# Final RMSNorm tail reworked: per-token-tile statistics, an early overflow-flag load and the tail placed inside an If/Else on the Scalar and Vector engines

A Trainium2 kernel in raw Bass, reviewed for correctness before it was run.

## The reference

~~~python
import jax, jax.numpy as jnp
from jax import lax
import numpy as np
D_MODEL = 1024
BATCH = 1
SEQ = 256
DEPTH = 2
CHUNK = 64
Q_BLOCK = 128
CONV_WIDTH = 1024
CONV_GROUPS = 16
CONV_K = 3
MLA_HEADS = 16
QK_NOPE = 64
QK_ROPE = 32
V_DIM = 64
Q_LORA = 256
KV_LORA = 128
ROPE_THETA = 10000.0
N_BRANCH = 2
D_FF_DENSE = 2816
N_EXPERTS = 8
TOP_K = 2
D_FF_EXPERT = 1792
N_DENSE = (DEPTH + 1) // 2
N_MOE = DEPTH // 2
EPS = 1e-6
IN_SIZES = (CONV_WIDTH, CONV_WIDTH, CONV_WIDTH, Q_LORA, KV_LORA + QK_ROPE, N_BRANCH * D_MODEL)
IN_COLS = sum(IN_SIZES)
kernel_name = "hybrid_shortconv_mla_moe_trunk"
def rmsnorm(x, g):
    xf = x.astype(jnp.float32)
    inv = lax.rsqrt(jnp.mean(xf * xf, axis=-1, keepdims=True) + EPS)
    return (xf * inv).astype(x.dtype) * g
def rope_tables(positions):
    inv_freq = ROPE_THETA ** (-jnp.arange(0, QK_ROPE, 2, dtype=jnp.float32) / QK_ROPE)
    ang = positions.astype(jnp.float32)[..., None] * inv_freq
    return jnp.cos(ang), jnp.sin(ang)
def apply_rope(t, cos, sin):
    t1, t2 = jnp.split(t, 2, axis=-1)
    cos = cos.astype(t.dtype)
    sin = sin.astype(t.dtype)
    return jnp.concatenate([t1 * cos - t2 * sin, t1 * sin + t2 * cos], axis=-1)
def short_conv_mixer(gate_b, gate_c, u, conv_w, w_out):
    z = gate_c * u
    z = lax.conv_general_dilated(
        z, conv_w.astype(z.dtype), window_strides=(1,), padding=[(CONV_K - 1, 0)],
        dimension_numbers=("NWC", "WIO", "NWC"), feature_group_count=CONV_WIDTH)
    return (gate_b * z) @ w_out
def chunk_causal_attention(q_nope, q_rope, k_nope, k_rope, v):
    B, S, H, _ = q_nope.shape
    n_blk = S // Q_BLOCK
    scale = (QK_NOPE + QK_ROPE) ** -0.5
    k_chunk = jnp.arange(S) // CHUNK
    def to_blocks(t):
        return jnp.moveaxis(t.reshape((B, n_blk, Q_BLOCK) + t.shape[2:]), 1, 0)
    def one_block(args):
        blk, qn, qr = args
        s = (jnp.einsum("bqhd,bkhd->bhqk", qn, k_nope).astype(jnp.float32)
             + jnp.einsum("bqhr,bkr->bhqk", qr, k_rope).astype(jnp.float32)) * scale
        q_chunk = (blk * Q_BLOCK + jnp.arange(Q_BLOCK)) // CHUNK
        mask = k_chunk[None, :] <= q_chunk[:, None]
        s = jnp.where(mask[None, None], s, -jnp.inf)
        p = jax.nn.softmax(s, axis=-1).astype(v.dtype)
        return jnp.einsum("bhqk,bkhd->bqhd", p, v)
    o = lax.map(one_block, (jnp.arange(n_blk), to_blocks(q_nope), to_blocks(q_rope)))
    return jnp.moveaxis(o, 0, 1).reshape(B, S, H, V_DIM)
def mla_mixer(c_q, c_kv_full, cos, sin, g_q, g_kv, w_uq, w_ukv, w_o):
    B, S, _ = c_q.shape
    c_q = rmsnorm(c_q, g_q)
    q = (c_q @ w_uq).reshape(B, S, MLA_HEADS, QK_NOPE + QK_ROPE)
    q_nope = q[..., :QK_NOPE]
    q_rope = apply_rope(q[..., QK_NOPE:], cos[:, :, None, :], sin[:, :, None, :])
    c_kv = rmsnorm(c_kv_full[..., :KV_LORA], g_kv)
    k_rope = apply_rope(c_kv_full[..., KV_LORA:], cos, sin)
    kv = (c_kv @ w_ukv).reshape(B, S, MLA_HEADS, QK_NOPE + V_DIM)
    k_nope = kv[..., :QK_NOPE]
    v = kv[..., QK_NOPE:]
    o = chunk_causal_attention(q_nope, q_rope, k_nope, k_rope, v)
    return o.reshape(B, S, MLA_HEADS * V_DIM) @ w_o
def swiglu(t, w_gate, w_up, w_down):
    return (jax.nn.silu(t @ w_gate) * (t @ w_up)) @ w_down
def moe_swiglu(x, w_router, w_gate, w_up, w_down):
    B, S, D = x.shape
    t = x.reshape(B * S, D)
    logits = (t @ w_router).astype(jnp.float32)
    top_vals, top_idx = lax.top_k(logits, TOP_K)
    top_w = jax.nn.softmax(top_vals, axis=-1)
    gates = jnp.sum(jax.nn.one_hot(top_idx, N_EXPERTS, dtype=jnp.float32) * top_w[..., None], axis=1)
    out = jnp.zeros_like(t)
    for e in range(N_EXPERTS):
        out = out + gates[:, e:e + 1].astype(t.dtype) * swiglu(t, w_gate[e], w_up[e], w_down[e])
    return out.reshape(B, S, D)
def setup_inputs(seed: int = 0) -> dict:
    key = jax.random.key(seed)
    ks = jax.random.split(key, 32)
    def nrm(k, shape, fan_in):
        return jax.random.normal(k, shape, jnp.float32) * (fan_in ** -0.5)
    def gain(k, shape):
        return 1.0 + 0.05 * jax.random.normal(k, shape, jnp.float32)
    x = jax.random.normal(ks[0], (BATCH, SEQ, D_MODEL), jnp.float32)
    offset = jax.random.randint(ks[1], (BATCH,), 0, 64, dtype=jnp.int32) * CHUNK
    positions = offset[:, None] + jnp.arange(SEQ, dtype=jnp.int32)[None, :]
    H = MLA_HEADS
    return {
        "x": x,
        "positions": positions,
        "norm_mix": gain(ks[2], (DEPTH, D_MODEL)),
        "w_in": nrm(ks[3], (DEPTH, D_MODEL, IN_COLS), D_MODEL),
        "b_gate": 0.02 * jax.random.normal(ks[4], (DEPTH, N_BRANCH * D_MODEL), jnp.float32),
        "conv_w": nrm(ks[5], (DEPTH, CONV_K, 1, CONV_WIDTH), CONV_K),
        "w_conv_out": nrm(ks[6], (DEPTH, CONV_WIDTH, D_MODEL), CONV_WIDTH),
        "norm_q": gain(ks[7], (DEPTH, Q_LORA)),
        "norm_kv": gain(ks[8], (DEPTH, KV_LORA)),
        "w_uq": nrm(ks[9], (DEPTH, Q_LORA, H * (QK_NOPE + QK_ROPE)), Q_LORA),
        "w_ukv": nrm(ks[10], (DEPTH, KV_LORA, H * (QK_NOPE + V_DIM)), KV_LORA),
        "w_attn_out": nrm(ks[11], (DEPTH, H * V_DIM, D_MODEL), H * V_DIM),
        "w_mix_out": nrm(ks[12], (DEPTH, D_MODEL, D_MODEL), D_MODEL),
        "norm_ffn": gain(ks[13], (DEPTH, D_MODEL)),
        "dense_w_gate": nrm(ks[14], (N_DENSE, D_MODEL, D_FF_DENSE), D_MODEL),
        "dense_w_up": nrm(ks[15], (N_DENSE, D_MODEL, D_FF_DENSE), D_MODEL),
        "dense_w_down": nrm(ks[16], (N_DENSE, D_FF_DENSE, D_MODEL), D_FF_DENSE),
        "router_w": nrm(ks[17], (N_MOE, D_MODEL, N_EXPERTS), D_MODEL),
        "moe_w_gate": nrm(ks[18], (N_MOE, N_EXPERTS, D_MODEL, D_FF_EXPERT), D_MODEL),
        "moe_w_up": nrm(ks[19], (N_MOE, N_EXPERTS, D_MODEL, D_FF_EXPERT), D_MODEL),
        "moe_w_down": nrm(ks[20], (N_MOE, N_EXPERTS, D_FF_EXPERT, D_MODEL), D_FF_EXPERT),
        "norm_final": gain(ks[21], (D_MODEL,)),
    }
def reference(x, positions, norm_mix, w_in, b_gate, conv_w, w_conv_out, norm_q, norm_kv,
              w_uq, w_ukv, w_attn_out, w_mix_out, norm_ffn, dense_w_gate, dense_w_up,
              dense_w_down, router_w, moe_w_gate, moe_w_up, moe_w_down, norm_final):
    cos, sin = rope_tables(positions)
    split_at = [int(v) for v in np.cumsum(IN_SIZES)[:-1]]
    h = x
    for layer in range(DEPTH):
        xn = rmsnorm(h, norm_mix[layer])
        proj = xn @ w_in[layer]
        gate_b, gate_c, u, c_q, c_kv_full, gate_logits = jnp.split(proj, split_at, axis=-1)
        y_a = short_conv_mixer(gate_b, gate_c, u, conv_w[layer], w_conv_out[layer])
        y_b = mla_mixer(c_q, c_kv_full, cos, sin, norm_q[layer], norm_kv[layer],
                        w_uq[layer], w_ukv[layer], w_attn_out[layer])
        g_a, g_b = jnp.split(jax.nn.sigmoid(gate_logits + b_gate[layer]), N_BRANCH, axis=-1)
        h = h + (g_a * y_a + g_b * y_b) @ w_mix_out[layer]
        xn = rmsnorm(h, norm_ffn[layer])
        i = layer // 2
        if layer % 2 == 0:
            f = swiglu(xn, dense_w_gate[i], dense_w_up[i], dense_w_down[i])
        else:
            f = moe_swiglu(xn, router_w[i], moe_w_gate[i], moe_w_up[i], moe_w_down[i])
        h = h + f
    return rmsnorm(h, norm_final)
_drawn_inputs = setup_inputs
def setup_inputs(seed=0):
    import zlib
    import numpy as np
    out = dict(_drawn_inputs(seed))
    spreads = {}
    factors = {'norm_q': 2.828, 'norm_kv': 3.466}
    for name, (base, spread) in spreads.items():
        noise = np.random.default_rng([zlib.crc32(name.encode()), seed]).standard_normal(out[name].shape)
        drawn = base * np.exp(spread * noise) if base else spread * noise
        out[name] = __import__('jax').numpy.asarray(drawn.astype(out[name].dtype))
    for name, factor in factors.items():
        out[name] = (out[name] * factor).astype(out[name].dtype)
    return out
~~~

## The kernel before

This version passed the check below.

Parts that the change does not touch are left out, as marked.

~~~python
from contextlib import ExitStack
import concourse.bass as bass
import numpy as np
from concourse import mybir
F32 = mybir.dt.float32
F32R = mybir.dt.float32r
I32 = mybir.dt.int32
U32 = mybir.dt.uint32
ACT = mybir.ActivationFunctionType
ALU = mybir.AluOpType
AX = mybir.AxisListType.X
ds = bass.ds
P = 128
D = 1024
KC = D // P
S = 256
NT = S // P
DEPTH = 2
CHUNK = 64
CONV_K = 3
HEADS, NOPE, ROPE, VD = 16, 64, 32, 64
QK = NOPE + ROPE
RH = ROPE // 2
Q_LORA, KV_LORA = 256, 128
LAT = Q_LORA + KV_LORA + ROPE
LC = (Q_LORA + KV_LORA) // P
F_DENSE, F_EXPERT, EXPERTS = 2816, 1792, 8
EPS = 1e-6
THETA = 10000.0
SCALE = float(QK) ** -0.5
MASKED = -1e30
NB = 512
HB = 256
HC = HB // P
SLOT = 2048
G_CHUNKS = ((0, 3), (3, 3), (6, 2))
COL_B, COL_C, COL_U, COL_LAT, COL_G = 0, D, 2 * D, 3 * D, 3 * D + LAT
BLK_LAT, BLK_CU, BLK_B, BLK_GATE0, BLK_UQ, BLK_UKV, BLK_CONV, BLK_GATE, BLK_CONV1, BLK_ATT, BLK_MIX, MIXER = (
    0, 1, 5, 7, 8, 9, 10, 11, 14, 15, 17, 19)
DENSE = F_DENSE // HB
MIX = (0, MIXER + DENSE)
FFN = (MIXER, 2 * MIXER + DENSE)
SLAB_SIZES = tuple(n * NB for _, n in G_CHUNKS)
LAT_SIZES = tuple(n * LAT for _, n in G_CHUNKS)
UQ_SIZES = (2 * NB,) * 3
UKV_SIZES = (2 * NB, NB, NB)
FFN_SIZES = (SLOT,) * 3
# ... lines 48 to 60 left out
GRANULE_AHEAD = {6 * g + s: (BLK_GATE + g + 1, j) for g in range(2) for s, j in ((2, 0), (4, 1), (6, 2))}
# ... lines 62 to 64 left out
GATE_BLK = (BLK_GATE0, BLK_GATE, BLK_GATE + 1, BLK_GATE + 2)
GATE_PAIR = (PAIR_GATE0, PAIR_GATE, PAIR_GATE + 1, PAIR_GATE + 2)
GATE_SLOTS = 6
HALF = F_EXPERT // 2
HN, HK = HALF // 2, HALF // P
FIRST_KEY = 4096.0
GU_N = 2 * KC
STEPS = 2 * EXPERTS
ROUNDS = 2
RAW_SLOTS, W_SLOTS, SLOT_W = 12, 8, 1024
GRANULES = [(r, k, n) for r in range(ROUNDS) for k in range(STEPS + 1) for n in range(GU_N + HK)
            if (k < STEPS if n < GU_N else k > 0)]
SEQ = {g: i for i, g in enumerate(GRANULES)}
PER_ROUND = len(GRANULES) // ROUNDS
def granule_width(n):
    return HALF if n < GU_N else D
PAIRS_E = EXPERTS // 2
SMALL = P // 2
# ... lines 83 to 86 left out
SPLITS = []
for i in range(0, len(GRANULES), 2):
    SPLITS += [(i, 2)] if granule_width(GRANULES[i][2]) == granule_width(GRANULES[i + 1][2]) else [(i, 1), (i + 1, 1)]
SPLIT_OF = {i + x: m for m, (i, n) in enumerate(SPLITS) for x in range(n)}
def slot_history(slots):
    return [i - slots if i >= slots else None for i in range(len(GRANULES))]
H_SLOTS = (2, 3, 4, 5)
def h_slots_read(r, slots):
    return SPLIT_OF[max(i for i in range(PER_ROUND * r, PER_ROUND * (r + 1)) if (i + RAW_SLOTS // 2) % RAW_SLOTS in slots)] + 1
RAW_BEFORE, W_BEFORE = slot_history(RAW_SLOTS), slot_history(W_SLOTS)
BETWEEN = {(STEPS - 1, 20): ("hidden", STEPS - 1, 0)}
# ... lines 98 to 110 left out
BETWEEN_ORDER = [BETWEEN[at] for at in sorted(BETWEEN)]
TURN = {what: i for i, what in enumerate(BETWEEN_ORDER)}
def build_trunk(nc, x, positions, norm_mix, w_in, b_gate, conv_w, w_conv_out, norm_q, norm_kv, w_uq, w_ukv,
# ... lines 114 to 116 left out
    with ctx:
# ... lines 118 to 131 left out
        def sem(name):
            return ctx.enter_context(nc.semaphore(name))
# ... lines 134 to 148 left out
        COL_LAT_GAIN, COL_NORM = DEPTH * CONV_K * KC, DEPTH * (CONV_K * KC + LC)
        NCOL = COL_NORM + 2 * DEPTH * KC
# ... lines 151 to 210 left out
        bank = [ctx.enter_context(nc.psum_tensor(f"bank{i}", [P, NB], F32)) for i in range(8)]
        B_QK, B_S, B_PT, B_O = 4, 5, 6, 7
        B_T = 4
        T_FIRST, T_MIXER1 = (0, 1, 2, 3, 6, 7, 0, 1), (6, 7, 6, 7)
        B_LAT, B_LT = 4, 6
# ... lines 216 to 242 left out
        e_raw_in = [sem(f"e_raw_in{s}") for s in range(RAW_SLOTS)]
        e_hi_made, e_lo_made, e_used, e_silu_made, e_hid_made, e_hid_tr, e_hT_hi_made, e_hT_lo_made = (sem(n) for n in (
            "e_hi_made", "e_lo_made", "e_used", "e_silu_made", "e_hid_made", "e_hid_tr", "e_hT_hi_made", "e_hT_lo_made"))
        logits_made, lmax_made, lexp_made, rw_scaled, hT_act, hT_dve, ones_made, angle_made, sines_made = (sem(n) for n in (
            "logits_made", "lmax_made", "lexp_made", "rw_scaled", "hT_act", "hT_dve", "ones_made", "angle_made", "sines_made"))
        weighed, squared, var_made, weighted, scaled_act, scaled_dve, h_hi_made, h_lo_made, first_columns, order_made, gates_made, gate_tr, gate_in, e_fold_made, e_folded = (sem(n) for n in (
            "weighed", "squared", "var_made", "weighted", "scaled_act", "scaled_dve", "h_hi_made", "h_lo_made", "first_columns", "order_made", "gates_made", "gate_tr", "gate_in", "e_fold_made", "e_folded"))
        down_made, dve_link, pool_link, stored = (sem(n) for n in ("down_made", "dve_link", "pool_link", "stored"))
        B_GU, B_HT = 4, 6
        B_X, B_Y, B_GATE, B_UP = (2, 3), (0, 1), (4, 5), (6, 7)
        B_XHI, B_XLO = (4, 5, 6, 7), (2, 3, 0, 1)
        B_BACK = (4, 5, 6, 7)
        BACK_ORDER = (0, 2, 1, 3)
        OUTS = 1 + PAIRS
        def by_dve(pair, t):
            return pair == PAIR_GATE0 or pair >= PAIR_GATE or (t == 0 and PAIR_UKV <= pair < PAIR_CONV)
        def wait_read(eng, L, pair, t):
            mine = [by_dve(p, t) == by_dve(pair, t) for p in range(PAIRS)]
            eng.wait_ge((dve_out if by_dve(pair, t) else act_out)[t], sum(mine) * L + sum(mine[:pair + 1]))
        def wait_residual(eng, N):
            if N == 0:
                for u in range(2):
                    eng.wait_ge(h_in[u], 16)
            elif N % 2:
                for t in range(NT):
                    wait_read(eng, N // 2, PAIRS - 1, t)
            else:
                eng.wait_ge(h_new, (4, 4 + 4 * PAIRS_E)[N // 2 - 1])
        def tap_col(L, n, c):
            at_col = (L * CONV_K + n) * KC + c
# ... lines 273 to 276 left out
        FIRST = [(c, j, c - c0) for j, (c0, n) in enumerate(G_CHUNKS) for c in range(c0, c0 + n)]
        LAST_OF = {c0 + n - 1: j for j, (c0, n) in enumerate(G_CHUNKS)}
        def norm_gain_col(N, c):
# ... lines 280 to 282 left out
            return cols[:, at_col:at_col + 1]
        def wait_out(eng, L, pair, t):
            if pair == PAIR_UKV and t == 1:
                pair, t = pair + 1, 0
            if t == 0:
                eng.wait_ge(out_made, OUTS * L + 1 + pair + 1)
            else:
                b, j = ((BLK_CU + pair, 2) if pair < PAIR_UQ else (BLK_UQ, pair - PAIR_UQ) if pair < PAIR_UKV else
                        (BLK_UKV, pair - PAIR_UKV - 1) if pair < PAIR_CONV else (BLK_CONV + pair - PAIR_CONV, 2))
                eng.wait_ge(used[j], MIX[L] + b + 1)
        def wait_pair_free(eng, L, pair, t):
            if pair >= 2:
                wait_read(eng, L, pair - 2, t)
        def raw_of(i, n=1):
            at_slot = (i + RAW_SLOTS // 2) % RAW_SLOTS
# ... lines 298 to 313 left out
        def small_both(p):
            return slice(P + 2 * P * (p % 2), 2 * P + 2 * P * (p % 2))
        def wait_x_read(eng, r, what):
            kind, n, q = what
            if kind == "hidden":
                eng.wait_ge(e_hT_lo_made, 2 * (STEPS * r + n) + q + 1)
            elif kind == "tokens_hi":
                eng.wait_ge(x_hi_in, 4 * (EXPERTS // 2 * r + n) + q + 1)
            elif kind == "tokens_lo":
                eng.wait_ge(x_lo_in, 4 * (EXPERTS // 2 * r + n) + q + 1)
            elif kind == "sel":
                eng.wait_ge(selT_in, EXPERTS // 2 * r + n + 1)
            elif kind == "gate":
                eng.wait_ge(gate_in, PAIRS_E * r + n + 1)
            else:
                eng.wait_ge(h_new, 4 + 4 * (PAIRS_E * r + n) + q + 1)
        def second_round(eng, round_of, after=None):
            eng.wait_ge(flag_made, 1)
            over = eng.value_load(flag[0:1, 0:1], min_val=0, max_val=1)
            with eng.If(over > 0):
                round_of(1)
                if after is not None:
                    after()
        block = ctx.enter_context(nc.Block())
        @block.sync
        def _(sp):
            loaded_reg = sp.alloc_register("loaded")
            def load(b, j, first, parts, settled=False):
                at_span_start = isinstance(b, int) and b == first
                before = {FFN[0]: MIX[0], MIX[1]: FFN[0], FFN[1]: MIX[1]}.get(first) if at_span_start else first
                loaded = raw_value(b - 1, j, before) if settled or b >= 1 else None
                if not isinstance(b, int):
                    sp.reg_mov(loaded_reg, loaded)
                    loaded = sp.snap(loaded_reg)
                if settled or b >= 2:
# ... lines 349 to 378 left out
            for L in range(DEPTH):
                B = MIX[L]
# ... lines 381 to 408 left out
                else:
                    def expert_loads(r):
                        experts_at = {}
                        if r:
                            sp.wait_ge(back_made, 4 * PAIRS_E)
                        for i in range(PER_ROUND * r, PER_ROUND * (r + 1)):
                            _, k, n = GRANULES[i]
# ... lines 416 to 425 left out
                                sp.wait_ge(lo_made[s % 6 // 2], MIX[1] + (BLK_MIX, BLK_MIX + 1)[s < RAW_SLOTS // 2] + 1)
                            else:
                                sp.wait_ge(e_lo_made, SPLIT_OF[RAW_BEFORE[i]] + 1)
                            if n < GU_N:
                                w, c, col = (moe_w_gate, moe_w_up)[n // KC][0], n % KC, k % 2 * HALF
                                src = w[ds(experts_at[k // 2], 1), c * P:(c + 1) * P, col:col + HALF]
                            else:
                                row = ((k - 1) % 2 * HK + n - GU_N) * P
                                src = moe_w_down[0][ds(experts_at[(k - 1) // 2], 1), row:row + P, :]
                            sp.dma_start(raw_of(i)[:, 0, :], src.rearrange("o p n -> (o p) n")).then_inc(e_raw_in[i % RAW_SLOTS], 16)
                    expert_loads(0)
                    second_round(sp, expert_loads)
            for u in range(2):
                part = slice(u * NB, (u + 1) * NB)
                for t, scaled in enumerate((scaled_act, scaled_dve)):
                    sp.wait_ge(scaled, u + 1)
                    sp.dma_start(out[0, t * P:(t + 1) * P, part], weighted_sum[:, t, part]).then_inc(stored, 16)
            sp.wait_ge(stored, 16 * 4)
        @block.gpsimd
        def _(pool):
            links = [0]
            def link(ins):
                links[0] += 1
                ins.then_inc(pool_link, 1)
                pool.wait_ge(pool_link, links[0])
            for t in range(NT):
                pool.dma_start(pos_i[:, t:t + 1], positions[0, t * P:(t + 1) * P].rearrange("(p o) -> p o", o=1)).then_inc(pos_in, 16)
# ... lines 453 to 465 left out
            def norm_root(N):
                pool.wait_ge(sq_act, N + 1)
                pool.wait_ge(sq_dve, N + 1)
                link(pool.tensor_scalar(var, sq_sum, 1.0 / D, EPS, ALU.mult, ALU.add))
                pool.tensor_tensor(rstd[N], var, minus_half[:, 0:2], ALU.pow).then_inc(rstd_made, 1)
            norm_root(0)
            pool.dma_start(rwt[:, :].rearrange("p (c e) -> p c e", e=EXPERTS),
                           router_w[0].rearrange("(c p) e -> p c e", p=P)).then_inc(router_in, 16)
            for L in range(DEPTH):
# ... lines 475 to 479 left out
                link(pool.tensor_tensor(lat_rstd, lat_var, minus_half, ALU.pow))
                pool.wait_ge(rstd_made, 2 * L + 1)
                for n in range(2):
                    pool.tensor_tensor(lat_rstd[:, 2 * n:2 * n + 2], lat_rstd[:, 2 * n:2 * n + 2], rstd[2 * L],
# ... lines 484 to 489 left out
                if L == 1:
                    pool.dma_start(gain[:, :], norm_ffn[1].partition_broadcast(P)).then_inc(gain_in, 16)
                    pool.iota(iota_i[:, :], pattern=[[1, S]], base=1, channel_multiplier=0).then_inc(iota_made, 1)
                    link(pool.memset(ones[:, :], 1.0))
                    pool.affine_select(out=tri[:, :], in_=ones[:, :], compare_op=ALU.is_ge, fill=0.0, base=0,
                                       pattern=[[1, P]], channel_multiplier=-1).then_inc(iota_made, 1)
                norm_root(2 * L + 1)
                if L == 0:
                    pool.wait_ge(m_made, 4)
                    for t in range(NT):
                        pool.dma_start(gates[:, t, :], b_gate[1].partition_broadcast(P)).then_inc(bias_in, 16)
            pool.wait_ge(weighed, 2 * NT)
            pool.wait_ge(gain_in, 16)
            pool.dma_start(gain[:, :], norm_final.partition_broadcast(P)).then_inc(gain_in, 16)
            pool.wait_ge(var_made, 1)
            pool.tensor_tensor(rstd[4], var, minus_half[:, 0:2], ALU.pow).then_inc(rstd_made, 1)
        @block.scalar
        def _(act):
            def hi(b, j, n, first, settled=False):
                act.wait_ge(raw_in[j], raw_value(b, j, first))
                if settled or b >= 1:
                    reader, value = free_after(b, j) if isinstance(b, int) else (j, b)
                    act.wait_ge(used[reader], value)
                act.activation(w_hi[:, weight_slot(b, j), 0:n], raw[:, b % 2, j, 0:n], ACT.Copy).then_inc(hi_made[j], 1)
            def his(L, b):
                first = MIX[L] if b < MIXER else FFN[L]
                for j in range(3 if b < MIXER else 2):
                    hi(MIX[L] + b, j, mixer_sizes(b)[j], first)
            def square_tile(N):
                wait_residual(act, N)
                act.activation(xs[:, 0, :], h[:, 0, :], ACT.Square, accum_out=sq_sum[:, 0:1]).then_inc(sq_act, 1)
            def transposed_hi(use, dst, banks=range(4)):
                for n in banks:
# ... lines 523 to 532 left out
            def out_copy(L, pair, dst):
                for t in range(NT):
                    wait_out(act, L, pair, t)
                    act.activation(dst(t), bank[2 * (pair % 2) + t][:, :], ACT.Copy,
                                   scale=rstd[2 * L][:, t:t + 1] if pair < PAIR_UQ else 1.0).then_inc(act_out[t], 1)
            def mixer(L):
                B = MIX[L]
                if L == 0:
                    act.wait_ge(gain0_made, 1)
                    for n in range(4):
                        for c, j, at_c in FIRST[2 * n:2 * n + 2]:
                            act.wait_ge(tr_made if c % 2 else first_tr, n + 1)
                            act.activation(aT_hi[:, c, :], bank[T_FIRST[c]][:, 0:S], ACT.Copy,
                                           scale=norm_gain_col(0, c)).then_inc(tr_hi if c % 2 else first_aT_hi, 1)
                            act.wait_ge(raw_in[LAST_OF[c]] if c in LAST_OF else first_in[c], 16)
                            act.activation(w_hi[:, j, at_c * LAT:(at_c + 1) * LAT], raw[:, 0, j, at_c * LAT:(at_c + 1) * LAT],
# ... lines 549 to 553 left out
                else:
# ... lines 555 to 558 left out
                    his(L, BLK_CU)
                act.wait_ge(rstd_made, 2 * L + 1)
                for t in range(NT):
                    act.wait_ge((out_made, used[2])[t], (OUTS * L + 1, MIX[L] + BLK_LAT + 1)[t])
                    for n, (a, b) in enumerate(((0, Q_LORA), (Q_LORA, Q_LORA + KV_LORA))):
                        act.activation(mixed[:, t, a:b], bank[B_LAT + t][:, a:b], ACT.Square, scale=rstd[2 * L][:, t:t + 1],
                                       accum_out=lat_sq[:, 2 * n + t:2 * n + t + 1]).then_inc(lat_squared, 1)
                for t in range(NT):
                    act.activation(mixed[:, t, LAT - ROPE:LAT], bank[B_LAT + t][:, LAT - ROPE:LAT], ACT.Copy,
                                   scale=rstd[2 * L][:, t:t + 1]).then_inc(lat_scaled, 1)
                if L == 0:
                    hi(B + BLK_CU + 1, 0, SLAB_SIZES[0], B)
                act.wait_ge(lat_rstd_made, 2 * (L + 1))
                for t in range(NT):
                    for n, (a, b) in enumerate(((0, Q_LORA), (Q_LORA, Q_LORA + KV_LORA))):
                        act.activation(mixed[:, t, a:b], bank[B_LAT + t][:, a:b], ACT.Copy,
                                       scale=lat_rstd[:, 2 * n + t:2 * n + t + 1]).then_inc(lat_scaled, 1)
                if L == 0:
                    act.wait_ge(angle_made, 1)
                    act.activation(ang[:, 2:4, :, :], ang[:, 0:2, :, :], ACT.Sin).then_inc(sines_made, 1)
                for p in range(6):
# ... lines 580 to 588 left out
                    if p == 1:
                        for c in range(LC):
                            act.wait_ge(lat_tr, 2 * L + (1 if c < 2 else 2))
                            act.activation(lT_hi[:, c, :], bank[B_LT + c // 2][:, c % 2 * S:(c % 2 + 1) * S], ACT.Copy,
                                           scale=latent_gain_col(L, c)).then_inc(lat_hi, 1)
                    if p == 4:
                        for n in range(4):
# ... lines 596 to 714 left out
            F = FFN[0]
            hi(F + 1, 0, SLOT, F, True)
            act.wait_ge(rstd_made, 2)
            silu(F, 0)
            hi(F + 1, 1, SLOT, F, True)
# ... lines 720 to 727 left out
            mixer(1)
            act.wait_ge(rstd_made, 4)
            for t in range(NT):
                act.wait_ge(weighed, 2 + t + 1)
                act.activation(xn_hi[:, t, :], hg[:, t, :], ACT.Copy, scale=rstd[3][:, t:t + 1]).then_inc(xn_hi_made, 1)
            act.wait_ge(lmax_made, 1)
            for t in range(NT):
                act.activation(rt[:, t, 5, 0:1], rt[:, t, 4, 0:1], ACT.Exp, scale=rstd[3][:, t:t + 1]).then_inc(lexp_made, 1)
            expert_hi(6)
            def tokens_of(b):
                return bank[b][:, 0:3 * P].rearrange("p (c s) -> p c s", c=2)
            def pair_hi(r, p, q, b):
                act.wait_ge(x_hi_tr, 4 * (PAIRS_E * r + p) + q + 1)
                dst = xT[:, 2 * q:2 * q + 2, :]
                act.activation(dst[:, :, small_hi(p)], tokens_of(b)[:, :, P:P + SMALL], ACT.Copy)
                act.activation(dst[:, :, 0:P], tokens_of(b)[:, :, 0:P], ACT.Copy).then_inc(x_hi_in, 1)
            def pair_lo(r, p, q, b):
                act.wait_ge(x_lo_tr, 4 * (PAIRS_E * r + p) + q + 1)
                dst = xT[:, 2 * q:2 * q + 2, :]
                act.activation(dst[:, :, small_lo(p)], tokens_of(b)[:, :, P:P + SMALL], ACT.Copy)
                act.activation(dst[:, :, 2 * P:3 * P], tokens_of(b)[:, :, 0:P], ACT.Copy).then_inc(x_lo_in, 1)
            def sel_transposed(r, p, b):
                act.wait_ge(selT_tr, PAIRS_E * r + p + 1)
                act.activation(selT[:, p % 2, :, :], bank[b][:, :].rearrange("p (x s) -> p x s", s=S), ACT.Copy).then_inc(selT_in, 1)
            def slot_gates(r, p, b):
                act.wait_ge(gate_tr, PAIRS_E * r + p + 1)
                act.activation(slot_gate[:, p % 2, :], bank[b][:, 0:2], ACT.Copy).then_inc(gate_in, 1)
            def fold_low(r, k, banks, part):
# ... lines 756 to 778 left out
            def output_hi(r, e):
                act.wait_ge(gate_in, PAIRS_E * r + e // 2 + 1)
                for u in range(2):
                    if e == EXPERTS - 1 and u == 0:
# ... lines 783 to 785 left out
                    act.activation(y_of[e % 2][0][:, u * NB:(u + 1) * NB], bank[B_Y[u]][:, :], ACT.Copy,
                                   scale=slot_gate[:, e // 2 % 2, e % 2:e % 2 + 1]).then_inc(y_hi_made, 1)
            def residual_high(r):
                act.wait_ge(h_new, 4 + 4 * (PAIRS_E * r + PAIRS_E - 1))
                act.wait_ge(e_lo_made, h_slots_read(r, H_SLOTS[0:2]))
                for t in range(NT):
                    act.activation(h_hi[:, t, :], h[:, t, :], ACT.Copy).then_inc(h_hi_made, 1)
            def experts(r):
# ... lines 794 to 805 left out
                        elif kind == "tokens_hi":
                            pair_hi(r, m, q, b)
                        elif kind == "tokens_lo":
                            pair_lo(r, m, q, b)
                        elif kind == "sel":
                            sel_transposed(r, m, b)
                        elif kind == "gate":
                            slot_gates(r, m, b)
                    if (k, n) == (STEPS - 1, GU_N + 3):
                        hidden_hi_half(r, STEPS - 1, 0, B_X[TURN["hidden", STEPS - 1, 0] % 2])
                    if (k, n) == (STEPS, GU_N + 3):
                        residual_high(r)
                def from_banks(k, n):
                    if k < STEPS and is_small(k):
                        if n == KC:
                            fold_low(r, k, B_GATE, 0)
                        elif n == KC + 3:
                            expert_silu(r, k, SMALL)
                        elif n == GU_N:
                            fold_low(r, k, B_UP, 1)
                    elif n == KC:
                        expert_silu(r, k, P)
                for i in range(PER_ROUND * r, PER_ROUND * (r + 1), 2):
                    for x in (i, i + 1):
                        if x == i + 1:
                            from_banks(*GRANULES[x][1:])
                            if x + 1 < PER_ROUND * (r + 1):
                                from_banks(*GRANULES[x + 1][1:])
                        elif x == PER_ROUND * r:
                            from_banks(*GRANULES[x][1:])
                        _, k, n = GRANULES[x]
                        between(k, n)
                        if n == GU_N + HK - 1 and k % 2 == 0:
                            output_hi(r, k // 2 - 1)
                    if i + W_SLOTS < PER_ROUND * (r + 1):
                        expert_hi(i + W_SLOTS)
            experts(0)
            second_round(act, experts, lambda: act.wait_ge(back_made, 8 * PAIRS_E))
            for i, n in enumerate(BACK_ORDER):
                act.wait_ge(back_made, 4 * (PAIRS_E - 1) + i + 1)
                act.activation(hg[:, n // 2, n % 2 * NB:(n % 2 + 1) * NB], bank[B_BACK[n]][:, :], ACT.Square, accum_out=part_sq[:, n // 2, n % 2:n % 2 + 1]).then_inc(squared, 1)
            act.wait_ge(rstd_made, 5)
            for u in range(2):
                act.wait_ge(weighted, 2 * u + 1)
                part = weighted_sum[:, 0, u * NB:(u + 1) * NB]
                act.activation(part, part, ACT.Copy, scale=rstd[4][:, 0:1]).then_inc(scaled_act, 1)
        @block.vector
        def _(dve):
            links = [0]
            def link(*ins):
                for i in ins:
                    links[0] += 1
                    i.then_inc(dve_link, 1)
                dve.wait_ge(dve_link, links[0])
            def lo(b, j, n):
                s = weight_slot(b, j)
                dve.wait_ge(hi_made[j], b + 1)
                dve.tensor_tensor(w_lo[:, s, 0:n], raw[:, b % 2, j, 0:n], w_hi[:, s, 0:n].bitcast(F32),
                                  ALU.subtract).then_inc(lo_made[j], 1)
            def los(L, b):
                for j in range(3 if b < MIXER else 2):
                    lo(MIX[L] + b, j, mixer_sizes(b)[j])
            def square_tile(N):
                wait_residual(dve, N)
                dve.tensor_tensor_reduce(out=xs[:, 1, :], in0=h[:, 1, :], in1=h[:, 1, :], scale=1.0, scalar=0.0,
                                         op0=ALU.mult, op1=ALU.add, accum_out=sq_sum[:, 1:2]).then_inc(sq_dve, 1)
            def final_norm():
                dve.wait_ge(gain_in, 32)
                def weigh_bank(i):
                    q = BACK_ORDER[i]
                    part = slice(q % 2 * NB, (q % 2 + 1) * NB)
                    dve.wait_ge(squared, i + 1)
                    dve.tensor_tensor(weighted_sum[:, q // 2, part], bank[B_BACK[q]][:, :], gain[:, part], ALU.mult).then_inc(weighted, 1)
                for i in range(3):
                    weigh_bank(i)
                dve.wait_ge(squared, 4)
                link(dve.tensor_tensor(var, part_sq[:, :, 0], part_sq[:, :, 1], ALU.add))
                dve.tensor_scalar(var, var, 1.0 / D, EPS, ALU.mult, ALU.add).then_inc(var_made, 1)
                weigh_bank(3)
                dve.wait_ge(rstd_made, 5)
                dve.wait_ge(weighted, 4)
                for u in range(2):
                    part = weighted_sum[:, 1, u * NB:(u + 1) * NB]
                    dve.tensor_scalar(part, part, rstd[4][:, 1:2], None, ALU.mult).then_inc(scaled_dve, 1)
            def transposed_lo(use, dst, dst_hi, banks=range(4)):
                for n in banks:
                    dve.wait_ge(tr_hi, 4 * use + n + 1)
                    dve.tensor_tensor(dst[:, 2 * n:2 * n + 2, :], bank[B_T + n][:, :].rearrange("p (c s) -> p c s", s=S),
                                      dst_hi[:, 2 * n:2 * n + 2, :].bitcast(F32), ALU.subtract).then_inc(tr_lo, 1)
            def residual_lo(N, use, halves, at_bank=(4, 5, 6, 7)):
                for n in (n for u in halves for n in (2 * u, 2 * u + 1)):
                    dve.wait_ge(tr_hi, 4 * use + n + 1)
                    for x in range(2):
                        last = dve.scalar_tensor_tensor(out=aT_lo[:, 2 * n + x, :], in0=bank[at_bank[n]][:, x * S:(x + 1) * S],
                                                        scalar=norm_gain_col(N, 2 * n + x),
                                                        in1=aT_hi[:, 2 * n + x, :].bitcast(F32), op0=ALU.mult, op1=ALU.subtract)
                    last.then_inc(tr_lo, 1)
# ... lines 903 to 929 left out
            def add_down(t, u):
                dve.wait_ge((down_made, used[2])[u], (1, FFN[0] + DENSE)[u])
                part = h[:, t, u * NB:(u + 1) * NB]
                dve.tensor_tensor(part, part, bank[2 * t + u][:, :], ALU.add).then_inc(h_new, 1)
            def mixer(L):
                B = MIX[L]
                def add_bias(g):
                    for t in range(NT):
                        wait_out(dve, L, GATE_PAIR[g], t)
                        part = gates[:, t, g * NB:(g + 1) * NB]
                        dve.scalar_tensor_tensor(out=part, in0=bank[2 * (GATE_PAIR[g] % 2) + t][:, :], scalar=rstd[2 * L][:, t:t + 1],
                                                 in1=part, op0=ALU.mult, op1=ALU.add).then_inc(dve_out[t], 1)
                if L == 0:
                    dve.wait_ge(gain0_tr, 1)
# ... lines 944 to 1176 left out
            F = FFN[0]
# ... lines 1178 to 1201 left out
            def split_tokens(t):
                dve.wait_ge(xn_hi_made, t + 1)
                dve.scalar_tensor_tensor(out=xn_lo[:, t, :], in0=hg[:, t, :], scalar=rstd[3][:, t:t + 1],
                                         in1=xn_hi[:, t, :].bitcast(F32), op0=ALU.mult, op1=ALU.subtract).then_inc(xn_lo_made, 1)
            dve.wait_ge(rstd_made, 4)
            split_tokens(0)
            dve.wait_ge(chosen_made, 1)
# ... lines 1209 to 1240 left out
            def count_overflow():
# ... lines 1242 to 1244 left out
                link(dve.tensor_tensor(small[:, 40:41], small[:, 41:42], small[:, 35:36], ALU.max))
                dve.tensor_copy(flag[:, :], small[:, 40:41]).then_inc(flag_made, 1)
            def output_lo(E):
                e = E % EXPERTS
# ... lines 1249 to 1254 left out
            def add_output(E, q, b):
                dve.wait_ge(back_made, 4 * E + q + 1)
                part = h[:, q // 2, q % 2 * NB:(q % 2 + 1) * NB]
                dve.tensor_tensor(part, part, bank[b][:, :], ALU.add).then_inc(h_new, 1)
            def expert_hidden(r, k, rows):
                if is_small(k):
# ... lines 1261 to 1283 left out
            def experts(r):
                if r:
                    for q, b in enumerate(B_BACK):
                        dve.wait_ge(back_made, 4 * PAIRS_E)
                        dve.tensor_copy(h[:, q // 2, q % 2 * NB:(q % 2 + 1) * NB], bank[b][:, :]).then_inc(h_new, 1)
                choose(r, 0)
# ... lines 1290 to 1315 left out
                            add_output(PAIRS_E * r + m, q, b)
                    if k % 4 == 1 and n == 4 and k < STEPS - 4:
                        dve.wait_ge(selT_tr, EXPERTS // 2 * r + k // 4 + 1)
                        choose(r, k // 4 + 1)
                for i in range(PER_ROUND * r, PER_ROUND * (r + 1)):
                    _, k, n = GRANULES[i]
                    if (k, n) == (STEPS - 1, GU_N - 1):
                        expert_hidden(r, k, SMALL)
                    if (k, n) == (STEPS - 1, GU_N + 1):
                        hidden_lo_half(r, k, 0, B_X[TURN["hidden", k, 0] % 2])
                    if (k, n) == (STEPS, GU_N + 3):
                        residual_low(r)
                    if k < STEPS - 1 and n == (GU_N + 3 if is_small(k) else GU_N - 1):
                        expert_hidden(r, k, SMALL if is_small(k) else P)
                    between(k, n)
                    if n == GU_N + HK - 1 and k % 2 == 0:
                        output_lo(EXPERTS * r + k // 2 - 1)
                    if i % 2 and i + W_SLOTS < PER_ROUND * (r + 1):
                        expert_lo(i - 1 + W_SLOTS)
            experts(0)
            second_round(dve, experts, lambda: dve.wait_ge(back_made, 8 * PAIRS_E))
            final_norm()
        @block.tensor
        def _(pe):
            def product(dst, x_hi, x_lo, b_hi, b_lo, start, stop):
                pe.matmul(dst, x_hi, b_hi, start=start, stop=False)
                pe.matmul(dst, x_hi, b_lo, start=False, stop=False)
                return pe.matmul(dst, x_lo, b_hi, start=False, stop=stop)
            def tile(m, c, t):
                return m[:, c, t * P:(t + 1) * P]
            def w(L, j, c, n, width, m):
                return m[:, weight_slot(MIX[L], j), c * width:c * width + n]
            def slab(L, b, pair, x_hi, x_lo, use=None, after_granule_0=None):
                for j, (c0, nc_) in enumerate(G_CHUNKS):
# ... lines 1350 to 1587 left out
            F = FFN[0]
# ... lines 1589 to 1650 left out
            def bring_back(r, p, q, b, x, start):
# ... lines 1652 to 1658 left out
                if x:
                    last.then_inc(back_made, 1)
            def hidden_half_transposes(r, k, q, b):
                pe.wait_ge(e_hid_made, 2 * (STEPS * r + k) + 2)
# ... lines 1663 to 1679 left out
            def gate_up_granule(r, k, n):
                i, c, p = SEQ[r, k, n], n % KC, k // 4
                if k % 4 == 0 and n in range(0, KC, 2):
                    pe.wait_ge(x_lo_in, 4 * (PAIRS_E * r + p) + c // 2 + 1)
                if n == 0:
                    if k % 4 == 0:
                        pe.wait_ge(x_hi_in, 4 * (PAIRS_E * r + p) + 4)
                    if r or k:
                        pe.wait_ge(e_silu_made, 2 * (STEPS * r + k))
# ... lines 1689 to 1728 left out
            def experts(r):
                pe.wait_ge(sel_made, 2 * EXPERTS * r + 4)
                pe.wait_ge(xn_hi_made, NT)
                if r:
                    pe.wait_ge(h_new, 4 + 4 * PAIRS_E)
                for q, b in enumerate(B_XHI):
                    gather_hi(r, 0, q, b)
# ... lines 1736 to 1738 left out
                def between(k, n):
                    if (k, n) in BETWEEN:
# ... lines 1741 to 1746 left out
                        else:
                            pe.wait_ge(x_lo_in, 4 * (PAIRS_E * r) + 2)
                        if kind == "hidden":
                            hidden_half_transposes(r, m, q, b)
# ... lines 1751 to 1768 left out
                                last_granules(r, k)
                            elif (k, n) != (STEPS, GU_N + HK - 1):
                                down_granule(r, k, n)
                        if k == STEPS and GU_N <= n < GU_N + 4:
                            q = n - GU_N
                            bring_back(r, PAIRS_E - 1, q, B_BACK[q], 0, True)
                        if k < STEPS and is_small(k):
                            if n == KC + 2:
                                add_folded(r, k, B_GATE, 0)
                            elif n == GU_N + 2:
                                add_folded(r, k, B_UP, 1)
                        between(k, n)
                for q in BACK_ORDER:
                    t, part = q // 2, slice(q % 2 * NB, (q % 2 + 1) * NB)
                    pe.wait_ge(h_lo_made, NT * r + t + 1)
                    for part_of_h in (h_hi, h_lo):
                        pe.matmul(bank[B_BACK[q]][:, :], ident_r[:, :], part_of_h[:, t, part], start=False, stop=False)
                for q in BACK_ORDER:
                    bring_back(r, PAIRS_E - 1, q, B_BACK[q], 1, False)
            experts(0)
            second_round(pe, experts)
_INS = ["x", "positions", "norm_mix", "w_in", "b_gate", "conv_w", "w_conv_out", "norm_q", "norm_kv", "w_uq", "w_ukv",
        "w_attn_out", "w_mix_out", "norm_ffn", "dense_w_gate", "dense_w_up", "dense_w_down", "router_w",
        "moe_w_gate", "moe_w_up", "moe_w_down", "norm_final"]
def kernel(**inputs):
    import numpy as _np
    import concourse.bacc as _bacc
    from concourse import mybir as _mybir
    from concourse.bass_utils import run_bass_kernel_spmd as _run
    nc = _bacc.Bacc("TRN2", target_bir_lowering=False, num_devices=1)
    arrays, args = {}, []
    for name in _INS:
        a = _np.ascontiguousarray(inputs[name])
        arrays[f"in_{name}"] = a
        args.append(nc.dram_tensor(f"in_{name}", a.shape, _mybir.dt.from_np(a.dtype), kind="ExternalInput").ap())
    args.append(nc.dram_tensor("out_0", (1, S, D), F32, kind="ExternalOutput").ap())
# ... lines 1805 to 1808 left out
~~~

## The change

The change shortens the end of the kernel, between the last `bring_back` matmuls and the output stores. ACT squares each residual bank while DVE multiplies the same bank by the final gain. Each token tile gets its own mean, `pow` and scaling, so tile 0 can be stored before tile 1 is finished. ACT and DVE load the overflow flag during the last granules and then branch either straight into the tail or into the second expert round followed by the tail.

~~~diff
--- before.py
+++ after.py
@@ -251,9 +251,8 @@
         B_GU, B_HT = 4, 6
         B_X, B_Y, B_GATE, B_UP = (2, 3), (0, 1), (4, 5), (6, 7)
         B_XHI, B_XLO = (4, 5, 6, 7), (2, 3, 0, 1)
         B_BACK = (4, 5, 6, 7)
-        BACK_ORDER = (0, 2, 1, 3)
         OUTS = 1 + PAIRS
         def by_dve(pair, t):
             return pair == PAIR_GATE0 or pair >= PAIR_GATE or (t == 0 and PAIR_UKV <= pair < PAIR_CONV)
         def wait_read(eng, L, pair, t):
@@ -326,15 +325,20 @@
             elif kind == "gate":
                 eng.wait_ge(gate_in, PAIRS_E * r + n + 1)
             else:
                 eng.wait_ge(h_new, 4 + 4 * (PAIRS_E * r + n) + q + 1)
-        def second_round(eng, round_of, after=None):
+        def overflow(eng):
             eng.wait_ge(flag_made, 1)
-            over = eng.value_load(flag[0:1, 0:1], min_val=0, max_val=1)
-            with eng.If(over > 0):
+            return eng.value_load(flag[0:1, 0:1], min_val=0, max_val=1)
+        def second_round(eng, round_of):
+            with eng.If(overflow(eng) > 0):
                 round_of(1)
-                if after is not None:
-                    after()
+        def end_or_second_round(eng, over, round_of, end):
+            with eng.If(over < 1):
+                end(0)
+            with eng.Else():
+                round_of(1)
+                end(1)
         block = ctx.enter_context(nc.Block())
         @block.sync
         def _(sp):
             loaded_reg = sp.alloc_register("loaded")
@@ -434,11 +438,11 @@
                                 src = moe_w_down[0][ds(experts_at[(k - 1) // 2], 1), row:row + P, :]
                             sp.dma_start(raw_of(i)[:, 0, :], src.rearrange("o p n -> (o p) n")).then_inc(e_raw_in[i % RAW_SLOTS], 16)
                     expert_loads(0)
                     second_round(sp, expert_loads)
-            for u in range(2):
-                part = slice(u * NB, (u + 1) * NB)
-                for t, scaled in enumerate((scaled_act, scaled_dve)):
+            for t, scaled in enumerate((scaled_act, scaled_dve)):
+                for u in range(2):
+                    part = slice(u * NB, (u + 1) * NB)
                     sp.wait_ge(scaled, u + 1)
                     sp.dma_start(out[0, t * P:(t + 1) * P, part], weighted_sum[:, t, part]).then_inc(stored, 16)
             sp.wait_ge(stored, 16 * 4)
         @block.gpsimd
@@ -500,10 +504,11 @@
                         pool.dma_start(gates[:, t, :], b_gate[1].partition_broadcast(P)).then_inc(bias_in, 16)
             pool.wait_ge(weighed, 2 * NT)
             pool.wait_ge(gain_in, 16)
             pool.dma_start(gain[:, :], norm_final.partition_broadcast(P)).then_inc(gain_in, 16)
-            pool.wait_ge(var_made, 1)
-            pool.tensor_tensor(rstd[4], var, minus_half[:, 0:2], ALU.pow).then_inc(rstd_made, 1)
+            for t in range(NT):
+                pool.wait_ge(var_made, t + 1)
+                pool.tensor_tensor(rstd[4][:, t:t + 1], var[:, t:t + 1], minus_half[:, 0:1], ALU.pow).then_inc(rstd_made, 1)
         @block.scalar
         def _(act):
             def hi(b, j, n, first, settled=False):
                 act.wait_ge(raw_in[j], raw_value(b, j, first))
@@ -814,8 +819,10 @@
                     if (k, n) == (STEPS - 1, GU_N + 3):
                         hidden_hi_half(r, STEPS - 1, 0, B_X[TURN["hidden", STEPS - 1, 0] % 2])
                     if (k, n) == (STEPS, GU_N + 3):
                         residual_high(r)
+                        if r == 0:
+                            over.append(overflow(act))
                 def from_banks(k, n):
                     if k < STEPS and is_small(k):
                         if n == KC:
                             fold_low(r, k, B_GATE, 0)
@@ -838,18 +845,21 @@
                         if n == GU_N + HK - 1 and k % 2 == 0:
                             output_hi(r, k // 2 - 1)
                     if i + W_SLOTS < PER_ROUND * (r + 1):
                         expert_hi(i + W_SLOTS)
+            def end(r):
+                for q in range(4):
+                    act.wait_ge(back_made, 4 * (PAIRS_E * r + PAIRS_E - 1) + q + 1)
+                    act.activation(hg[:, q // 2, q % 2 * NB:(q % 2 + 1) * NB], bank[B_BACK[q]][:, :], ACT.Square, scale=D ** -0.5,
+                                   accum_out=part_sq[:, q // 2, q % 2:q % 2 + 1]).then_inc(squared, 1)
+                act.wait_ge(rstd_made, 5)
+                act.wait_ge(weighted, 2)
+                for u in range(2):
+                    part = weighted_sum[:, 0, u * NB:(u + 1) * NB]
+                    act.activation(part, part, ACT.Copy, scale=rstd[4][:, 0:1]).then_inc(scaled_act, 1)
+            over = []
             experts(0)
-            second_round(act, experts, lambda: act.wait_ge(back_made, 8 * PAIRS_E))
-            for i, n in enumerate(BACK_ORDER):
-                act.wait_ge(back_made, 4 * (PAIRS_E - 1) + i + 1)
-                act.activation(hg[:, n // 2, n % 2 * NB:(n % 2 + 1) * NB], bank[B_BACK[n]][:, :], ACT.Square, accum_out=part_sq[:, n // 2, n % 2:n % 2 + 1]).then_inc(squared, 1)
-            act.wait_ge(rstd_made, 5)
-            for u in range(2):
-                act.wait_ge(weighted, 2 * u + 1)
-                part = weighted_sum[:, 0, u * NB:(u + 1) * NB]
-                act.activation(part, part, ACT.Copy, scale=rstd[4][:, 0:1]).then_inc(scaled_act, 1)
+            end_or_second_round(act, over[0], experts, end)
         @block.vector
         def _(dve):
             links = [0]
             def link(*ins):
@@ -868,26 +878,27 @@
             def square_tile(N):
                 wait_residual(dve, N)
                 dve.tensor_tensor_reduce(out=xs[:, 1, :], in0=h[:, 1, :], in1=h[:, 1, :], scale=1.0, scalar=0.0,
                                          op0=ALU.mult, op1=ALU.add, accum_out=sq_sum[:, 1:2]).then_inc(sq_dve, 1)
-            def final_norm():
+            def end(r):
                 dve.wait_ge(gain_in, 32)
-                def weigh_bank(i):
-                    q = BACK_ORDER[i]
-                    part = slice(q % 2 * NB, (q % 2 + 1) * NB)
-                    dve.wait_ge(squared, i + 1)
-                    dve.tensor_tensor(weighted_sum[:, q // 2, part], bank[B_BACK[q]][:, :], gain[:, part], ALU.mult).then_inc(weighted, 1)
-                for i in range(3):
-                    weigh_bank(i)
-                dve.wait_ge(squared, 4)
-                link(dve.tensor_tensor(var, part_sq[:, :, 0], part_sq[:, :, 1], ALU.add))
-                dve.tensor_scalar(var, var, 1.0 / D, EPS, ALU.mult, ALU.add).then_inc(var_made, 1)
-                weigh_bank(3)
-                dve.wait_ge(rstd_made, 5)
+                for t in range(NT):
+                    for u in range(2):
+                        if (t, u) == (1, 1):
+                            mean_square(1)
+                        part = slice(u * NB, (u + 1) * NB)
+                        dve.wait_ge(back_made, 4 * (PAIRS_E * r + PAIRS_E - 1) + 2 * t + u + 1)
+                        dve.tensor_tensor(weighted_sum[:, t, part], bank[B_BACK[2 * t + u]][:, :], gain[:, part], ALU.mult).then_inc(weighted, 1)
+                    if t == 0:
+                        mean_square(0)
+                dve.wait_ge(rstd_made, 6)
                 dve.wait_ge(weighted, 4)
                 for u in range(2):
                     part = weighted_sum[:, 1, u * NB:(u + 1) * NB]
                     dve.tensor_scalar(part, part, rstd[4][:, 1:2], None, ALU.mult).then_inc(scaled_dve, 1)
+            def mean_square(t):
+                dve.wait_ge(squared, 2 * t + 2)
+                dve.tensor_scalar(var[:, t:t + 1], part_sq[:, t, 0:1], part_sq[:, t, 1:2], EPS, ALU.add, ALU.add).then_inc(var_made, 1)
             def transposed_lo(use, dst, dst_hi, banks=range(4)):
                 for n in banks:
                     dve.wait_ge(tr_hi, 4 * use + n + 1)
                     dve.tensor_tensor(dst[:, 2 * n:2 * n + 2, :], bank[B_T + n][:, :].rearrange("p (c s) -> p c s", s=S),
@@ -1324,18 +1335,20 @@
                     if (k, n) == (STEPS - 1, GU_N + 1):
                         hidden_lo_half(r, k, 0, B_X[TURN["hidden", k, 0] % 2])
                     if (k, n) == (STEPS, GU_N + 3):
                         residual_low(r)
+                        if r == 0:
+                            over.append(overflow(dve))
                     if k < STEPS - 1 and n == (GU_N + 3 if is_small(k) else GU_N - 1):
                         expert_hidden(r, k, SMALL if is_small(k) else P)
                     between(k, n)
                     if n == GU_N + HK - 1 and k % 2 == 0:
                         output_lo(EXPERTS * r + k // 2 - 1)
                     if i % 2 and i + W_SLOTS < PER_ROUND * (r + 1):
                         expert_lo(i - 1 + W_SLOTS)
+            over = []
             experts(0)
-            second_round(dve, experts, lambda: dve.wait_ge(back_made, 8 * PAIRS_E))
-            final_norm()
+            end_or_second_round(dve, over[0], experts, end)
         @block.tensor
         def _(pe):
             def product(dst, x_hi, x_lo, b_hi, b_lo, start, stop):
                 pe.matmul(dst, x_hi, b_hi, start=start, stop=False)
@@ -1777,14 +1790,14 @@
                                 add_folded(r, k, B_GATE, 0)
                             elif n == GU_N + 2:
                                 add_folded(r, k, B_UP, 1)
                         between(k, n)
-                for q in BACK_ORDER:
+                for q in range(4):
                     t, part = q // 2, slice(q % 2 * NB, (q % 2 + 1) * NB)
                     pe.wait_ge(h_lo_made, NT * r + t + 1)
                     for part_of_h in (h_hi, h_lo):
                         pe.matmul(bank[B_BACK[q]][:, :], ident_r[:, :], part_of_h[:, t, part], start=False, stop=False)
-                for q in BACK_ORDER:
+                for q in range(4):
                     bring_back(r, PAIRS_E - 1, q, B_BACK[q], 1, False)
             experts(0)
             second_round(pe, experts)
 _INS = ["x", "positions", "norm_mix", "w_in", "b_gate", "conv_w", "w_conv_out", "norm_q", "norm_kv", "w_uq", "w_ukv",
~~~

## The check

The check is the build for the chip, then a run in the instruction-level simulator with its race detector on. The run must end, and the outputs must be finite and agree with the reference within bounds. The ways it can end:

A. it passes
B. a data race: two accesses to the same memory (SBUF, PSUM or DRAM) that nothing orders, a PSUM bank conflict among them
C. a semaphore race: a wait that different increments can meet, or an increment or clear that is not ordered with a wait and can change what the wait sees
D. deadlock or hang: instructions wait on each other for ever, whether the build finds the cycle, the simulator stops, or the run times out
E. NaN or inf turns up in an output or on the way
F. wrong values: finite, but they differ from the reference by more than the check allows
G. a read of memory that was never written or still holds another tile's data, or an access out of bounds
H. the build refuses the kernel: no space, an operand or instruction that the hardware rules do not allow, or a check of the builder such as low-precision accumulation
I. the chip stops the program with an error

## The review, before the run

**PSUM banks 4 to 7 in the tail (highest risk).** PE writes `bank[B_BACK[q]]`, and the last `bring_back` of each q increments `back_made`. In the old code ACT squared the bank first. DVE then waited with `dve.wait_ge(squared, i + 1)` before its `tensor_tensor` on that bank.

That product reads only the bank and `gain`, so the visible code gives it no need of the square's result. The visible purpose of the wait was to keep the two engines out of one bank.

The new code drops it. ACT waits on `back_made >= 4 * (PAIRS_E * r + PAIRS_E - 1) + q + 1`, and DVE waits on the same expression with `2 * t + u + 1`. In round 0 both wait for 13, 14, 15 and 16, for banks 4, 5, 6 and 7. `squared` is now waited for only in `mean_square`, after both products of tile 0, and again before the last product.

- q=0: ACT Square and DVE multiply on bank 4 are both released by `back_made >= 13`. Nothing orders them. Each streams 512 columns on all 128 partitions, roughly 570 ns on ACT and 660 ns on DVE, so they overlap.
- q=1: bank 5 has the same pattern with 14.
- q=2: `mean_square(0)` makes DVE wait for `squared >= 2`, which orders the squares of banks 4 and 5 only. Bank 6 is open again.
- q=3: `mean_square(1)` waits for `squared >= 4`, so bank 7 is ordered.

Three of the four banks therefore have unordered ACT and DVE reads. The Trainium skill's PSUM page says two engines on one bank and quadrant collide, ScalarE reads against VectorE reads included, and that colliding reads return wrong data. What remains uncertain is whether the detector counts two reads as a bank conflict.

**`weighted_sum` against `hg`.** Their allocations are not shown. If they share bytes, the removed `squared` wait also ordered ACT's write to `hg` before DVE's write. That would be a data race too.

**Semaphore counts.**
- `rstd_made`: four norm roots, then two column writes. ACT waits for 5 and DVE for 6, and Pool issues them in order. Safe.
- `var_made`: two increments, and Pool waits `t + 1`. Safe.
- `weighted`: order is (0,0), (0,1), (1,0), (1,1). ACT's wait for 2 covers tile 0, and DVE waits for 4. Safe.
- `back_made`: PE now runs q as 0, 1, 2, 3, matching the thresholds. Round 1 gives 29 to 32. Safe.
- `scaled_act` and `scaled_dve`: two each. SP stores tile 0 and then tile 1, and the final wait is 64. Safe.

**Branches.** Both `end` calls use absolute thresholds, and exactly one runs. `end` no longer uses `link`, so the Python link count cannot run ahead of the branch taken. `over` is appended once, at `(STEPS, GU_N + 3)` with `r == 0`.

`flag_made` comes from `count_overflow` on DVE, whose call is not shown. It is absent from the visible end of the loop, so it very likely runs earlier. A later call would hang DVE. `eng.Else()` appears nowhere else in the shown code, which leaves a small build risk.

**Small tensors.** Pool may write `rstd[4]` column 1 while ACT reads column 0, and the bytes are disjoint. The same holds for the columns of `var`. `part_sq` is read only after `squared >= 2 * t + 2`. `mean_square` is defined after `end` but before any call of it.

**Numerics.** `scale=D ** -0.5` is exactly 1/32, so each accumulator holds its share of the mean square. Adding the two parts and EPS gives the right variance. `pow` with `minus_half[:, 0:1]` matches the [P,1] shape.

**PE side.** The identity matmuls still wait for `h_lo_made` of tile t. PE filling bank 5 while bank 4 is being read touches different banks. Safe.

The place deserving least trust is the pair of `back_made` waits in the two `end` functions. The old version bought that ordering at a cost in latency, and nothing replaces it.

Chances: A 36, B 51, C 2, D 3, E 1, F 2, G 1, H 3, I 1.

Forecast: B

## The result

The version failed with a data race.

~~~text
PsumBankConflict: PSUM bank conflict (core 0): Activation READ(bank4) and the earlier DVE READ(bank4) both use PSUM bank 4, partitions 0-31, and nothing orders them: the earlier instruction is DVE instruction #982 and engine Activation is only synchronized with DVE instructions through #980. Two engines may not access one 2048-byte PSUM bank within the same 32-partition quadrant at the same time, reads included and whether or not their bytes overlap (here partitions 0-127 on DVE and 0-127 on Activation): the bank is one single-ported RAM per partition and the hardware does not arbitrate. On trn2 the NEFF runs to completion and NRT reports TRAINIUM_NC_ERROR_TYPE_PSUM_COLLISION (NRT_EXEC_COMPLETED_WITH_ERR, code 1004), a colliding read can return corrupted data and a colliding Activation or DVE write is mostly dropped; measured for every pairing of a PE write, an Activation read or write and a DVE read or write in one block, clean across quadrants and across banks. Order the two with a semaphore wait, or put them on different banks. (neuron-cc's scheduler fences such pairs, in a pass concourse does not run; Tile serializes the accesses to each PSUM bank.)
Prior Instruction I-9024 : DVE TensorTensor wait:S[back_made]>=13 out=[dt.float32@weighted_sum_78_set:[[2048, 128], [1, 512]]] in=[dt.float32@bank4_set:[[512, 128], [1, 512]], dt.float32@gain_63_set:[[1024, 128], [1, 512]]] op=AluOpType.mult  update:S[weighted]++1
Current Instruction I-6040 : ACT Activation wait:S[back_made]>=13 out=[dt.float32@hg_79_set:[[2048, 128], [1, 512]], dt.float32@small_71_set+36:[[64, 128], [1, 1]]] in=[dt.float32@bank4_set:[[512, 128], [1, 512]], 0, 0.03125, 0] func=ActivationFunctionType.Square  update:S[squared]++1
~~~

## The repair

A later version passed the same check. Against the failing version:

~~~diff
--- before.py
+++ after.py
@@ -873,37 +873,33 @@
                 dve.tensor_tensor(w_lo[:, s, 0:n], raw[:, b % 2, j, 0:n], w_hi[:, s, 0:n].bitcast(F32),
                                   ALU.subtract).then_inc(lo_made[j], 1)
             def los(L, b):
                 for j in range(3 if b < MIXER else 2):
                     lo(MIX[L] + b, j, mixer_sizes(b)[j])
             def square_tile(N):
                 wait_residual(dve, N)
                 dve.tensor_tensor_reduce(out=xs[:, 1, :], in0=h[:, 1, :], in1=h[:, 1, :], scale=1.0, scalar=0.0,
                                          op0=ALU.mult, op1=ALU.add, accum_out=sq_sum[:, 1:2]).then_inc(sq_dve, 1)
-            def end(r):
+            def end(_):
                 dve.wait_ge(gain_in, 32)
                 for t in range(NT):
                     for u in range(2):
-                        if (t, u) == (1, 1):
-                            mean_square(1)
+                        if u:
+                            dve.wait_ge(squared, 2 * t + 2)
+                            dve.tensor_scalar(var[:, t:t + 1], part_sq[:, t, 0:1], part_sq[:, t, 1:2], EPS, ALU.add, ALU.add).then_inc(var_made, 1)
                         part = slice(u * NB, (u + 1) * NB)
-                        dve.wait_ge(back_made, 4 * (PAIRS_E * r + PAIRS_E - 1) + 2 * t + u + 1)
+                        dve.wait_ge(squared, 2 * t + u + 1)
                         dve.tensor_tensor(weighted_sum[:, t, part], bank[B_BACK[2 * t + u]][:, :], gain[:, part], ALU.mult).then_inc(weighted, 1)
-                    if t == 0:
-                        mean_square(0)
                 dve.wait_ge(rstd_made, 6)
                 dve.wait_ge(weighted, 4)
                 for u in range(2):
                     part = weighted_sum[:, 1, u * NB:(u + 1) * NB]
                     dve.tensor_scalar(part, part, rstd[4][:, 1:2], None, ALU.mult).then_inc(scaled_dve, 1)
-            def mean_square(t):
-                dve.wait_ge(squared, 2 * t + 2)
-                dve.tensor_scalar(var[:, t:t + 1], part_sq[:, t, 0:1], part_sq[:, t, 1:2], EPS, ALU.add, ALU.add).then_inc(var_made, 1)
             def transposed_lo(use, dst, dst_hi, banks=range(4)):
                 for n in banks:
                     dve.wait_ge(tr_hi, 4 * use + n + 1)
                     dve.tensor_tensor(dst[:, 2 * n:2 * n + 2, :], bank[B_T + n][:, :].rearrange("p (c s) -> p c s", s=S),
                                       dst_hi[:, 2 * n:2 * n + 2, :].bitcast(F32), ALU.subtract).then_inc(tr_lo, 1)
             def residual_lo(N, use, halves, at_bank=(4, 5, 6, 7)):
                 for n in (n for u in halves for n in (2 * u, 2 * u + 1)):
                     dve.wait_ge(tr_hi, 4 * use + n + 1)
                     for x in range(2):
~~~

## Which parts matter

Each of these was run through the same check:

- only the part of the repair at lines 886 to 892 (from `if (t, u) == (1, 1):`) of the failing version: passed the check

## Why

**The fault.** Two engines read the same PSUM bank in the tail, and nothing puts one read before the other.

ACT's new `end` reads each bank after `act.wait_ge(back_made, 4 * (PAIRS_E * r + PAIRS_E - 1) + q + 1)`. DVE's new `end` reads it after `dve.wait_ge(back_made, 4 * (PAIRS_E * r + PAIRS_E - 1) + 2 * t + u + 1)`.

`PAIRS_E` is 4. With `r` = 0 and the first bank (`q` = 0, so `t` = 0 and `u` = 0) both waits come to 4 * 3 + 1 = 13. The message prints `wait:S[back_made]>=13` on both instructions. With `r` = 1 the number would be 29, so the reported pair belongs to `end(0)`.

A common wait orders each reader after PE's write. It does not order the readers against each other.

The earlier version had that order. Its `weigh_bank` waited with `dve.wait_ge(squared, i + 1)`, and ACT's Square of the same bank makes that increment. The change replaced this wait with the one on `back_made`. The products need no value from the squares. The wait kept the two engines apart and, through ACT's own wait on `back_made`, put the product after PE's write; the new wait keeps only the second order.

The detector met DVE's `TensorTensor` on `bank4` as #982, while Activation was synchronized with DVE only through #980. It refused the pair, "reads included and whether or not their bytes overlap".

**The other banks, by reading.**
- Bank 5 is open in the same way, at 14.
- Bank 6 is open at 15. `mean_square(0)` waits for `squared` >= 2, which covers only the squares of banks 4 and 5.
- Bank 7 is ordered, because `mean_square(1)` waits for `squared` >= 4 before its product.

The report stops at bank 4, so a complaint about bank 5 or 6 is not run.

**The repair.** The part at lines 886 to 892 of the failing version passed alone, so it is sufficient. Its deciding line is `dve.wait_ge(squared, 2 * t + u + 1)`, which replaces the wait on `back_made`. DVE's product on each bank now starts only after ACT's Square of that bank has completed.

This cures the fault rather than hiding it, because the two reads really happen one after the other. The order after PE's write is kept through ACT, which waits for `back_made` before each Square. The numbers 1 to 4 need no `r`, because only one of `end(0)` and `end(1)` runs and `squared` starts from zero in either.

The same part also moves tile 0's variance ahead of that tile's second product, as tile 1's already was. On the text, that move with the old waits kept would order bank 5, with bank 7 ordered already, and leave 4 and 6 open, so it is no cure (not run). A smaller repair, by reading, is the changed wait with the two `mean_square` calls left in place (not run).

**Lines outside the fault.** The rename `def end(_)` and the removal of the `mean_square` definition are tidying, since the part passed without them. The If/Else, the early `overflow` load, the removal of `BACK_ORDER`, the per-tile `pow` and the new store order all stay in the version that passed.

**Not settled.** No run separates the changed wait from the moved variance. Nothing shows how much time the tail gains or loses.

## On a chip

Very likely: both reads are released by the same `back_made` count, and the Trainium skill's PSUM page reports that a ScalarE read and a VectorE read overlapping on one bank and quadrant raise `PSUM_COLLISION` (status 1004) and that colliding reads mostly return wrong data. The squares or the weighted products could then be corrupt; the tool's message says the same, and no chip run of this kernel is shown.

## The review in hindsight

The review forecast B and named the reported pair: "ACT Square and DVE multiply on bank 4 are both released by `back_made >= 13`. Nothing orders them." The deciding step was to ask what the removed `squared` wait had ordered, seeing that the product did not use the square's result. It then worked out the thresholds bank by bank, which also separated bank 7 from the three open banks.

Its main weakness is the doubt "whether the detector counts two reads as a bank conflict", which left 36 on a pass. The page it had just cited includes reads against reads, and the removed wait itself was a sign, since the product used nothing that ACT had computed. The message settles the point with "reads included".

The aside on `weighted_sum` and `hg` sharing bytes was not what the check reported. The places it closed, namely the semaphore counts, the branches, the small tensors, the numerics and the PE order, all remain in the version that passed.

## What to carry to other kernels

When a change drops a semaphore wait because the consumer needs no value from the producer, check whether that wait also kept two engines off one PSUM bank. Two readers that wait for the same write are ordered by that wait after the writer but not against each other, and the Trainium skill's PSUM page counts reads by two engines that overlap in time on one bank and quadrant as a collision. Go through the banks one at a time, because a wait placed for another purpose, such as the one in `mean_square`, may cover some of them and leave the rest open.
